# A change to a kernel

A Trainium2 kernel in Tile. Each change is traced through the code before it is run; then its result is given, and at the end why.

## The inputs

From the reference program:

~~~python
D_MODEL = 1024
BATCH = 1
SEQ = 2048
DEPTH = 1
N_MIXERS = 4
EXPAND = 2
EXP_WIDTH = EXPAND * D_MODEL
CHUNK = 128
GM_HEADS = 8
GM_HEAD_DIM = EXP_WIDTH // GM_HEADS
CONV_WIDTH = 31
SHORT_CONV_WIDTH = 3
POOL_WINDOWS = (2, 4, 8, 16)
POOL_GROUP = EXP_WIDTH // len(POOL_WINDOWS)
EPS = 1e-6
N_GM = (DEPTH + 3) // N_MIXERS
N_CV = (DEPTH + 2) // N_MIXERS
N_SC = (DEPTH + 1) // N_MIXERS
N_PL = DEPTH // N_MIXERS
kernel_name = "hybrid_interleaved_conv_pool_gmlp_encoder"
_first_inputs = setup_inputs
_narrow_inputs = setup_inputs
~~~

The reference program's inputs, by name, type and shape:

~~~text
x: float32 [1, 2048, 1024]
c: float32 [1, 1024]
norm_g: float32 [1, 1024]
ada_w: float32 [1, 1024, 3072]
ada_b: float32 [1, 3072]
gm_w_in: float32 [1, 1024, 6144]
gm_ln_g: float32 [1, 2048]
gm_ln_b: float32 [1, 2048]
gm_sp_w: float32 [1, 8, 128, 128]
gm_sp_b: float32 [1, 8, 128]
gm_w_out: float32 [1, 2048, 1024]
cv_w_in: float32 [0, 1024, 6144]
cv_dw_w: float32 [0, 31, 2048]
cv_dw_b: float32 [0, 2048]
cv_ln_g: float32 [0, 2048]
cv_ln_b: float32 [0, 2048]
cv_w_out: float32 [0, 2048, 1024]
sc_w_in: float32 [0, 1024, 8192]
sc_conv_w: float32 [0, 3, 2048]
sc_w_out: float32 [0, 2048, 1024]
pl_w_in: float32 [0, 1024, 4096]
pl_w: float32 [0, 4, 512, 512]
pl_b: float32 [0, 4, 512]
pl_scale: float32 [0, 2048]
pl_w_out: float32 [0, 2048, 1024]
final_g: float32 [1024]
~~~

## The kernel

This version passes the check below.

~~~python
from contextlib import ExitStack
import concourse.bass as bass
import concourse.tile as tile
from concourse import mybir
from concourse.masks import make_identity
from concourse._compat import with_exitstack
F32 = mybir.dt.float32
F32R = mybir.dt.float32r
BF16 = mybir.dt.bfloat16
AF = mybir.ActivationFunctionType
ALU = mybir.AluOpType
PSUM = bass.MemoryType.PSUM
DRAM = bass.MemoryType.DRAM
P = 128
EPS = 1e-6
@with_exitstack
def kernel_body(
    ctx: ExitStack,
    tc: tile.TileContext,
    x: bass.AP,
    c: bass.AP,
    norm_g: bass.AP,
    ada_w: bass.AP,
    ada_b: bass.AP,
    w_in: bass.AP,
    ln_g: bass.AP,
    ln_b: bass.AP,
    sp_w: bass.AP,
    sp_b: bass.AP,
    w_out: bass.AP,
    final_g: bass.AP,
    out: bass.AP,
):
    nc = tc.nc
    T, D = x.shape
    E = w_out.shape[0]
    H = sp_w.shape[0]
    NB = 2
    TB = T // NB
    HT = TB // 2
    NCH = TB // P
    KD = D // P
    KH = KD // 2
    KE = E // P
    FU = E // H
    FB = 512
    NDB = D // FB
    const = ctx.enter_context(tc.tile_pool(name="const", bufs=1))
    spool = ctx.enter_context(tc.tile_pool(name="spool", bufs=1))
    wraw = ctx.enter_context(tc.tile_pool(name="wraw", bufs=2))
    whp = ctx.enter_context(tc.tile_pool(name="whp", bufs=4))
    wlp = ctx.enter_context(tc.tile_pool(name="wlp", bufs=4))
    cp = ctx.enter_context(tc.tile_pool(name="cp", bufs=15))
    small = ctx.enter_context(tc.tile_pool(name="small", bufs=2))
    acc = ctx.enter_context(tc.tile_pool(name="acc", bufs=6, space=PSUM))
    aux = ctx.enter_context(tc.tile_pool(name="aux", bufs=2, space=PSUM))
    dram = ctx.enter_context(tc.tile_pool(name="dram", bufs=1, space=DRAM))
    def acc_bank(name):
        return acc.tile([P, 512], F32, tag="acc", name=name)
    def aux_bank(name):
        return aux.tile([P, 512], F32, tag="aux", name=name)
    v_dram = [dram.tile([P, NCH, FU], F32, name=f"v_dram{j}") for j in range(H)]
    g_dram = [[dram.tile([P, TB], F32, name=f"g_dram{b}_{e}") for e in range(KE)] for b in range(NB)]
    h_dram = [dram.tile([P, TB], F32, name=f"h_dram{k}") for k in range(KD)]
    gate_dram = dram.tile([1, D], F32, name="gate_dram")
    addt_dram = dram.tile([P, KE, P], F32, name="addt_dram")
    ident = const.tile([P, P], F32, name="ident")
    make_identity(nc, ident)
    ones = const.tile([P, P], F32, name="ones")
    nc.vector.memset(ones, 1.0)
    mhalf = const.tile([P, NCH], F32, name="mhalf")
    nc.vector.memset(mhalf, -0.5)
    mscale = const.tile([P, KD], F32, name="mscale")
    mshift = const.tile([P, KD], F32, name="mshift")
    c_act = const.tile([P, KD], F32, name="c_act")
    lncols = const.tile([P, 2 * KE], F32, name="lncols")
    R_LG, R_LB = 0, KE
    spT = const.tile([P, H, P], F32, name="spT")
    wq = {
        "v": w_in[:, E:2 * E].rearrange("(k p) f -> p k f", p=P),
        "u": w_in[:, 0:E].rearrange("(k p) f -> p k f", p=P),
        "z": w_in[:, 2 * E:3 * E].rearrange("(k p) f -> p k f", p=P),
    }
    ada_v = ada_w.rearrange("(k p) n -> p k n", p=P)
    def rstd_of(ss, n, name):
        r = small.tile([P, n], F32, tag="rstd", name=name)
        m = small.tile([P, n], F32, tag="rstd_in", name=name + "_m")
        nc.vector.tensor_scalar(m, ss, 1.0 / D, EPS, op0=ALU.mult, op1=ALU.add)
        nc.gpsimd.tensor_tensor(r, m, mhalf[:, :n], op=ALU.pow)
        return r
    def normalize_x(xt, name):
        sq = c_tile(f"sq_{name}", (P, D), BF16)
        ss = small.tile([P, 1], F32, tag="ss", name=f"ss_{name}")
        nc.scalar.activation(sq, xt, AF.Square, accum_out=ss)
        r = rstd_of(ss, 1, f"r_{name}")
        nc.vector.tensor_scalar(xt, xt, r, None, op0=ALU.mult)
    def split(hi, lo, src):
        nc.scalar.activation(hi, src, AF.Copy)
        nc.vector.tensor_tensor(lo, src, hi.bitcast(F32), op=ALU.subtract)
    def split_w(src, name, shape=(P, KH, P)):
        hi = whp.tile(list(shape), F32R, tag="hi", name=f"hi_{name}")
        lo = wlp.tile(list(shape), F32R, tag="lo", name=f"lo_{name}")
        split(hi, lo, src)
        return hi, lo
    def mm3(ps, sh, sl, mh, ml, first, last):
        nc.tensor.matmul(ps, lhsT=sh, rhs=mh, start=first, stop=False)
        nc.tensor.matmul(ps, lhsT=sh, rhs=ml, start=False, stop=False)
        nc.tensor.matmul(ps, lhsT=sl, rhs=mh, start=False, stop=last)
    def c_tile(name, shape=(P, HT), dt=F32):
        return cp.tile(list(shape), dt, tag="c", name=name)
    A11, A12, A22, S1, S2, S3, S4 = range(7)
    S = [[None] * KH for _ in range(7)]
    def s_slot(i, k, part, dt, name, shape=(P, HT)):
        return spool.tile(list(shape), dt, tag=f"s{part}{i}_{k}", name=name)
    def put(b, i, k, src):
        hi = s_slot(i, k, "h", F32R, f"sh_{b}_{i}_{k}")
        lo = s_slot(i, k, "l", F32R, f"sl_{b}_{i}_{k}")
        split(hi, lo, src)
        S[i][k] = (hi, lo)
    def comb(b, i, k, p, q, op, t=None):
        if t is None:
            t = c_tile(f"st_{b}_{i}_{k}")
        nc.vector.tensor_tensor(t, p, q, op=op)
        put(b, i, k, t)
        return t
    R_C, R_G, R_SH, R_SC, NR = 0, KD, 2 * KD, 3 * KD, 4 * KD
    NF = 6
    def mod_load(j):
        aw = wraw.tile([P, 2, KD, P], F32, tag="raw", name=f"aw_{j}")
        for s in range(2):
            nc.sync.dma_start(aw[:, s], ada_v[:, :, s * D + j * P:s * D + (j + 1) * P])
        return aw
    def mod_block(cols, j, aw):
        am = s_slot(A22, j % KH, "hl"[j // KH], F32, f"am_{j}", (P, 2, 2, P))
        for k in range(KD):
            a = am[:, k % 2]
            if k < 2:
                nc.vector.tensor_scalar(a, aw[:, :, k, :], c_act[:, k:k + 1], None, op0=ALU.mult)
            else:
                nc.vector.scalar_tensor_tensor(
                    a, aw[:, :, k, :], c_act[:, k:k + 1], a, op0=ALU.mult, op1=ALU.add
                )
        pm = aux_bank(f"pm_{j}")
        for s in range(2):
            for i in range(2):
                nc.tensor.matmul(
                    pm[:, s:s + 1], lhsT=am[:, i, s, :], rhs=ones[:, 0:1],
                    start=i == 0, stop=i == 1,
                )
        nc.vector.tensor_tensor(
            mscale[:, j:j + 1], pm[:, 1:2], cols[:, R_SC + j:R_SC + j + 1], op=ALU.add
        )
        nc.vector.tensor_scalar(
            mscale[:, j:j + 1], mscale[:, j:j + 1], 1.0, cols[:, R_G + j:R_G + j + 1],
            op0=ALU.add, op1=ALU.mult,
        )
        nc.vector.tensor_tensor(
            mshift[:, j:j + 1], pm[:, 0:1], cols[:, R_SH + j:R_SH + j + 1], op=ALU.add
        )
    def modulate(out, src, k):
        nc.scalar.activation(
            out, src, AF.Identity, bias=mshift[:, k:k + 1], scale=mscale[:, k:k + 1]
        )
    def load_half(pool, m):
        tiles = []
        for ch in range(HT // P):
            xt = pool.tile([P, D], F32, tag="x", name=f"x_{m}_{ch}", bufs=4)
            t0 = m * HT + ch * P
            nc.sync.dma_start(xt, x[t0:t0 + P, :])
            tiles.append(xt)
        return tiles
    def transpose_half(tiles, m, k, bank):
        ps = bank(f"psx_{m}_{k}")
        for ch, xt in enumerate(tiles):
            nc.tensor.transpose(ps[:, ch * P:(ch + 1) * P], xt[:, k * P:(k + 1) * P], ident)
        return ps
    def first_load(k):
        src = w_in[k * P:(k + 1) * P, E:E + NF * FU].rearrange("p (j f) -> p j f", f=FU)
        pieces = []
        for i, (j0, j1) in enumerate(((0, 4), (4, NF))):
            raw = s_slot(S1 if k < KH else S2, k % KH, "hl"[i], F32, f"wf_{k}_{i}", (P, j1 - j0, P))
            nc.sync.dma_start(raw, src[:, j0:j1, 0:P])
            pieces.append(raw)
        return pieces
    def first_split(k, pieces):
        ws = []
        for i, raw in enumerate(pieces):
            n = raw.shape[1]
            hi = whp.tile([P, n, P], F32R, tag="hi", name=f"hi_wf_{k}_{i}")
            lo = wlp.tile([P, n, P], F32R, tag="lo", name=f"lo_wf_{k}_{i}")
            nc.scalar.activation(hi, raw, AF.Copy)
            nc.gpsimd.tensor_tensor(lo, raw, hi.bitcast(F32), op=ALU.subtract)
            ws += [(hi[:, j, :], lo[:, j, :]) for j in range(n)]
        return ws
    class Unit:
        def __init__(self, b, kind, j):
            self.b, self.kind, self.j = b, kind, j
            self.name = f"{b}_{kind}_{j}"
            self.c1 = self.c11 = self.u2 = self.raw = None
            self.func = AF.Silu if kind == "z" else AF.Gelu_apprx_tanh
        def load(self):
            raw = wraw.tile([P, KD, FU], F32, tag="raw", name=f"raw_{self.name}")
            nc.sync.dma_start(raw, wq[self.kind][:, :, self.j * FU:(self.j + 1) * FU])
            self.raw = raw
            self.b11, self.b12 = raw[:, 0:KH, 0:P], raw[:, 0:KH, P:FU]
            self.b21, self.b22 = raw[:, KH:KD, 0:P], raw[:, KH:KD, P:FU]
        def prod(self, i, w, name):
            hi, lo = w
            ps = acc_bank(f"{name}_{self.name}")
            for k in range(KH):
                mm3(ps, hi[:, k, :], lo[:, k, :], *S[i][k], k == 0, k == KH - 1)
            return ps
        def tile(self, name):
            return c_tile(f"{name}_{self.name}")
        def finish(self, t):
            nc.scalar.activation(t, t, self.func)
        def add(self, ps, t, out=None):
            nc.vector.tensor_tensor(t if out is None else out, ps, t, op=ALU.add)
        def p1(self, ps=None):
            if ps is None:
                w = split_w(self.b11, f"b11_{self.name}")
                ps = self.prod(A11, w, "p1")
            self.c1 = self.tile("c1")
            nc.scalar.activation(self.c1, ps, AF.Copy)
        def t1(self):
            nc.vector.tensor_tensor(self.b11, self.b12, self.b11, op=ALU.subtract)
        def p5(self):
            n = self.name
            w = split_w(self.b11, f"t1_{n}")
            nc.vector.tensor_tensor(self.b11, self.b22, self.b11, op=ALU.subtract)
            self.ps5 = self.prod(S1, w, "p5")
        def p6(self):
            n = self.name
            w = split_w(self.b11, f"t2_{n}")
            nc.vector.tensor_tensor(self.b11, self.b21, self.b11, op=ALU.subtract)
            nc.vector.tensor_tensor(self.b12, self.b22, self.b12, op=ALU.subtract)
            ps = self.prod(S2, w, "p6")
            if self.c11 is None:
                self.u2 = self.tile("u2")
            else:
                self.u2 = self.c1
            self.u4 = self.tile("u4")
            self.add(ps, self.c1, self.u2)
            self.add(self.ps5, self.u2, self.u4)
        def p3(self):
            w = split_w(self.b22, f"b22_{self.name}")
            ps = self.prod(S4, w, "p3")
            self.c12 = self.tile("c12")
            self.add(ps, self.u4, self.c12)
            self.finish(self.c12)
        def p7(self):
            w = split_w(self.b12, f"t3_{self.name}")
            ps = self.prod(S3, w, "p7")
            self.add(ps, self.u4)
            self.finish(self.u4)
            self.add(ps, self.u2)
        def p4(self):
            w = split_w(self.b11, f"t4_{self.name}")
            ps = self.prod(A22, w, "p4")
            self.add(ps, self.u2)
            self.finish(self.u2)
        def p2(self, ps=None):
            if ps is None:
                w = split_w(self.b21, f"b21_{self.name}")
                ps = self.prod(A12, w, "p2")
            self.c11 = self.tile("c11") if self.u2 is None else self.c1
            self.add(ps, self.c1, self.c11)
            self.finish(self.c11)
        def parts(self):
            return {(0, 0): self.c11, (0, 1): self.c12, (1, 0): self.u2, (1, 1): self.u4}
    def after_v(u, m, f, ct, stats):
        n = f"{u.name}_{m}_{f}"
        ps = aux_bank(f"psv_{n}")
        for i in range(HT // P):
            nc.tensor.transpose(ps[:, i * P:(i + 1) * P], ct[:, i * P:(i + 1) * P], ident)
        vt = c_tile(f"vt_{n}", (P, HT // P, P))
        nc.scalar.activation(vt, ps.rearrange("p (i f) -> p i f", f=P), AF.Copy)
        c0 = m * (HT // P)
        for i in range(HT // P):
            nc.vector.bn_stats(stats[:, c0 + i, 2 * u.j + f, :], vt[:, i, :])
        nc.sync.dma_start(
            v_dram[u.j][:, c0:c0 + HT // P, f * P:(f + 1) * P], vt
        )
    def load_v(b, j, mv, lr):
        vt = vp.tile([P, NCH, FU], F32, tag="v", name=f"vn_{b}_{j}")
        nc.sync.dma_start(vt, v_dram[j])
        for ch in range(NCH):
            nc.vector.tensor_scalar(
                vt[:, ch, :], vt[:, ch, :], mv[:, ch, 0:1], lr[:, ch:ch + 1],
                op0=ALU.subtract, op1=ALU.mult,
            )
        at = vp.tile([P, 2, P], F32, tag="at", name=f"at_{b}_{j}")
        nc.sync.dma_start(at, addt_dram[:, 2 * j:2 * j + 2, :])
        return vt, at
    def after_u(u, vt, at):
        for m in range(2):
            for f in range(2):
                cb = 2 * u.j + f
                pm = aux_bank(f"pmix_{u.name}_{m}_{f}")
                for i in range(NCH // 2):
                    nc.tensor.matmul(
                        pm[:, i * P:(i + 1) * P],
                        lhsT=vt[:, m * (NCH // 2) + i, f * P:(f + 1) * P], rhs=spT[:, u.j, :],
                        start=True, stop=True,
                    )
                t = c_tile(f"t_{u.name}_{m}_{f}", (P, NCH // 2, P))
                nc.vector.scalar_tensor_tensor(
                    t, pm.rearrange("p (n t) -> p n t", t=P), lncols[:, R_LG + cb:R_LG + cb + 1],
                    at[:, f:f + 1, :].broadcast_to([P, NCH // 2, P]), op0=ALU.mult, op1=ALU.add,
                )
                ct = u.parts()[m, f]
                nc.vector.tensor_tensor(ct, ct, t.rearrange("p n t -> p (n t)"), op=ALU.mult)
    def after_z(u, uu):
        for f in range(2):
            for m in range(2):
                ct = u.parts()[m, f]
                nc.vector.tensor_tensor(ct, uu.parts()[m, f], ct, op=ALU.mult)
                nc.sync.dma_start(g_dram[u.b][2 * u.j + f][:, m * HT:(m + 1) * HT], ct)
    def prepare_ln():
        lrows = c_tile("lrows", (P, P))
        nc.sync.dma_start(lrows[0:KE, :], ln_g.rearrange("o (k p) -> (o k) p", p=P))
        nc.sync.dma_start(lrows[KE:2 * KE, :], ln_b.rearrange("o (k p) -> (o k) p", p=P))
        ps = aux_bank("ps_lrows")
        nc.tensor.transpose(ps[:, :2 * KE], lrows[:2 * KE, :], ident[:2 * KE, :2 * KE])
        nc.vector.tensor_copy(lncols, ps[:, :2 * KE])
    def prepare_spatial(g):
        sp_sb = c_tile(f"sp_sb_{g}", (P, 4, P))
        nc.sync.dma_start(sp_sb, sp_w[4 * g:4 * g + 4].rearrange("h p q -> p h q"))
        spb = c_tile(f"spb_{g}", (P, 4, P))
        nc.sync.dma_start(
            spb,
            sp_b[4 * g:4 * g + 4].rearrange("(o h) p -> o h p", o=1).broadcast_to([P, 4, P]),
        )
        ps = aux_bank(f"ps_sp_{g}")
        for i in range(4):
            nc.tensor.transpose(ps[:, i * P:(i + 1) * P], sp_sb[:, i, :], ident)
        nc.vector.tensor_copy(
            spT[:, 4 * g:4 * g + 4, :], ps.rearrange("p (h q) -> p h q", q=P)
        )
        ps = aux_bank(f"ps_rs_{g}")
        nc.tensor.matmul(ps, lhsT=ones, rhs=spT[:, 4 * g:4 * g + 4, :], start=True, stop=True)
        at = vp.tile([P, 4, 2, P], F32, tag="v", name=f"addt_{g}")
        for i in range(4):
            for f in range(2):
                cb = (4 * g + i) * 2 + f
                nc.vector.scalar_tensor_tensor(
                    at[:, i, f, :], ps[:, i * P:(i + 1) * P],
                    lncols[:, R_LB + cb:R_LB + cb + 1], spb[:, i, :],
                    op0=ALU.mult, op1=ALU.add,
                )
        nc.sync.dma_start(
            addt_dram[:, 8 * g:8 * g + 8, :], at.rearrange("p h f q -> p (h f) q")
        )
    def prepare_gate():
        gm = vp.tile([P, D], F32, tag="v", name="gm")
        for k2 in range(KD // 2):
            gw = wraw.tile([P, 2, D], F32, tag="raw", name=f"gw_{k2}")
            nc.sync.dma_start(gw, ada_v[:, 2 * k2:2 * k2 + 2, 2 * D:3 * D])
            for i in range(2):
                k = 2 * k2 + i
                if k == 0:
                    nc.vector.tensor_scalar(gm, gw[:, 0, :], c_act[:, 0:1], None, op0=ALU.mult)
                else:
                    nc.vector.scalar_tensor_tensor(
                        gm, gw[:, i, :], c_act[:, k:k + 1], gm, op0=ALU.mult, op1=ALU.add
                    )
        grow = vp.tile([P, D], F32, tag="v", name="grow")
        nc.sync.dma_start(grow[0:1, :], ada_b[:, 2 * D:3 * D])
        for b in range(NDB):
            ps = aux_bank(f"ps_gate_{b}")
            sl = slice(b * FB, (b + 1) * FB)
            nc.tensor.matmul(ps, lhsT=ones, rhs=gm[:, sl], start=True, stop=True)
            nc.vector.tensor_tensor(grow[0:1, sl], ps[0:1, :], grow[0:1, sl], op=ALU.add)
        nc.sync.dma_start(gate_dram, grow[0:1, :])
    def prepare_h(tp):
        xt = vp.tile([P, 2, D], F32, tag="v", name=f"x_1_{tp}")
        t0 = TB + tp * 2 * P
        nc.sync.dma_start(xt, x[t0:t0 + 2 * P, :].rearrange("(i p) d -> p i d", p=P))
        for i in range(2):
            normalize_x(xt[:, i, :], f"1_{tp}_{i}")
        for k2 in range(KD // 2):
            ps = aux_bank(f"psh_{tp}_{k2}")
            ht = c_tile(f"ht_{tp}_{k2}", (P, 2, 2 * P))
            for kk in range(2):
                k = 2 * k2 + kk
                for i in range(2):
                    nc.tensor.transpose(
                        ps[:, (2 * kk + i) * P:(2 * kk + i + 1) * P],
                        xt[:, i, k * P:(k + 1) * P], ident,
                    )
            for kk in range(2):
                k = 2 * k2 + kk
                modulate(ht[:, kk, :], ps[:, 2 * kk * P:2 * (kk + 1) * P], k)
                nc.sync.dma_start(h_dram[k][:, tp * 2 * P:(tp + 1) * 2 * P], ht[:, kk, :])
    stats = const.tile([P, NCH, KE, 6], F32, name="stats")
    mv = const.tile([P, NCH, 2], F32, name="mv")
    lm = const.tile([P, NCH], F32, name="lm")
    lr = const.tile([P, NCH], F32, name="lr")
    def layer_norm():
        for ch in range(NCH):
            nc.vector.bn_aggr(mv[:, ch, :], stats[:, ch])
        nc.vector.tensor_scalar(lm, mv[:, :, 1], EPS, None, op0=ALU.add)
        nc.gpsimd.tensor_tensor(lr, lm, mhalf, op=ALU.pow)
    for b in range(NB):
        order = range(H) if b else [*range(NF, H), *range(NF)]
        units = [Unit(b, "v", j) for j in order]
        for j in range(H):
            units += [Unit(b, "u", j), Unit(b, "z", j)]
        done = set()
        def after_c11(u):
            after_v(u, 0, 0, u.c11, stats)
            done.add((u.j, 0, 0))
        if b == 0:
            with tc.tile_pool(name="start", bufs=1) as st:
                rows = st.tile([P, P], F32, name="rows")
                nc.sync.dma_start(rows[R_C:R_C + KD, :], c.rearrange("o (k p) -> (o k) p", p=P))
                nc.sync.dma_start(
                    rows[R_G:R_G + KD, :], norm_g.rearrange("o (k p) -> (o k) p", p=P)
                )
                nc.sync.dma_start(
                    rows[R_SH:R_SH + 2 * KD, :],
                    ada_b[:, 0:2 * D].rearrange("o (k p) -> (o k) p", p=P),
                )
                cols = st.tile([P, NR], F32, name="cols")
                ps_r = aux_bank("ps_rows")
                nc.tensor.transpose(ps_r[:, :NR], rows[:NR, :], ident[:NR, :NR])
                nc.scalar.activation(c_act, ps_r[:, R_C:R_C + KD], AF.Silu)
                nc.vector.tensor_copy(cols, ps_r[:, :NR])
                aw = mod_load(0)
                xh = load_half(st, 0)
                wf = first_load(0)
                mod_block(cols, 0, aw)
                for ch, xt in enumerate(xh):
                    normalize_x(xt, f"0_{ch}")
                a1, first, firsts = [], [], units[H - NF:H]
                for k in range(KD):
                    ps = transpose_half(xh, 0, k, acc_bank if k < 5 else aux_bank)
                    t = s_slot(S4, k % KH, "hl"[k // KH], F32, f"a1_{k}")
                    nc.scalar.activation(t, ps, AF.Copy)
                    a1.append(t)
                x2 = load_half(st, 1)
                for ch, xt in enumerate(x2):
                    normalize_x(xt, f"0_{4 + ch}")
                for k in range(KD):
                    if k:
                        mod_block(cols, k, aw)
                    if k + 1 < KD:
                        aw = mod_load(k + 1)
                    modulate(a1[k], a1[k], k)
                    i = A11 if k < KH else A12
                    put(0, i, k % KH, a1[k])
                    ws = first_split(k, wf)
                    if k + 1 < KD:
                        wf = first_load(k + 1)
                    for j in range(NF):
                        if k % KH == 0:
                            if k:
                                firsts[j].p1(first[j])
                                first[j] = acc_bank(f"p2_{j}")
                            else:
                                first.append(acc_bank(f"p1_{j}"))
                        mm3(
                            first[j], *ws[j], *S[i][k % KH], k % KH == 0, k % KH == KH - 1
                        )
                for j in range(NF):
                    firsts[j].p2(first[j])
                    if j:
                        after_c11(firsts[j - 1])
                a2 = {}
                for k in range(KH):
                    for kk in (k, k + KH):
                        ps = transpose_half(x2, 1, kk, aux_bank)
                        a2[kk] = s_slot(S3, k, "hl"[kk // KH], F32, f"a2_{kk}")
                        modulate(a2[kk], ps, kk)
                    put(0, A22, k, a2[k + KH])
                for u in units[:H - NF]:
                    u.load()
                    u.p1()
                    u.t1()
                    u.p2()
                after_c11(firsts[-1])
                tmp = [st.tile([P, HT], F32, tag="st", name=f"st_{k}", bufs=KH) for k in range(KH)]
                for k in range(KH):
                    comb(0, S1, k, a2[k], a2[k + KH], ALU.add, tmp[k])
                for k in range(KH):
                    comb(0, S2, k, tmp[k], a1[k], ALU.subtract, tmp[k])
                for k in range(KH):
                    comb(0, S3, k, a1[k], a2[k], ALU.subtract)
                for k in range(KH):
                    comb(0, S4, k, a1[k + KH], tmp[k], ALU.subtract, tmp[k])
        scope = ExitStack()
        vp = scope.enter_context(tc.tile_pool(name=f"vp{b}", bufs=2))
        heads = {}
        def after(i):
            u = units[i]
            if u.kind == "v":
                for (m, f), ct in u.parts().items():
                    if (u.j, m, f) not in done:
                        after_v(u, m, f, ct, stats)
                if b == 0:
                    if i == 0:
                        prepare_ln()
                    elif i < 3:
                        prepare_spatial(i - 1)
                    elif i < 7:
                        prepare_h(i - 3)
                    else:
                        prepare_gate()
                if i == H - 1:
                    layer_norm()
                    heads[0] = load_v(b, 0, mv, lr)
            elif u.kind == "u":
                after_u(u, *heads.pop(u.j))
                if u.j + 1 < H:
                    heads[u.j + 1] = load_v(b, u.j + 1, mv, lr)
                else:
                    scope.close()
            else:
                after_z(u, units[i - 1])
        for i, u in enumerate(units):
            if u.c1 is None:
                u.load()
                u.p1()
                u.t1()
            elif u.raw is None:
                u.load()
                u.t1()
            u.p5()
            u.p6()
            u.p3()
            if i:
                after(i - 1)
            u.p7()
            u.p4()
            if u.c11 is None:
                u.p2()
        after(len(units) - 1)
        with tc.tile_pool(name=f"out{b}", bufs=1) as op:
            gate = op.tile([P, D], F32, name=f"gate_{b}")
            nc.sync.dma_start(gate, gate_dram.broadcast_to([P, D]))
            fg = op.tile([P, D], F32, name=f"fg_{b}")
            nc.sync.dma_start(fg, final_g.rearrange("(o d) -> o d", o=1).broadcast_to([P, D]))
            for q in range(2):
                po = {}
                for ch in range(HT // P):
                    for db in range(NDB):
                        n = f"po_{b}_{q}_{ch}_{db}"
                        po[ch, db] = acc_bank(n) if len(po) < 6 else aux_bank(n)
                for e in range(KE):
                    n = f"{b}_{q}_{e}"
                    wr = op.tile([P, D], F32, tag="wr", name=f"wr_{n}", bufs=2)
                    nc.sync.dma_start(wr, w_out[e * P:(e + 1) * P, :])
                    gr = c_tile(f"gr_{n}")
                    nc.sync.dma_start(gr, g_dram[b][e][:, q * HT:(q + 1) * HT])
                    gh = c_tile(f"gh_{n}", dt=F32R)
                    gl = c_tile(f"gl_{n}", dt=F32R)
                    split(gh, gl, gr)
                    ws = [
                        split_w(wr[:, db * FB:(db + 1) * FB], f"o{db}_{n}", (P, FB))
                        for db in range(NDB)
                    ]
                    for ch in range(HT // P):
                        cs = slice(ch * P, (ch + 1) * P)
                        for db in range(NDB):
                            mm3(po[ch, db], gh[:, cs], gl[:, cs], *ws[db], e == 0, e == KE - 1)
                    if b + 1 < NB and e % 8 == 3:
                        k = 2 * q + e // 8
                        at = wraw.tile([P, 2, 2, HT], F32, tag="raw", name=f"a_{k}")
                        for i in range(2):
                            nc.sync.dma_start(
                                at[:, i].rearrange("p m t -> p (m t)"), h_dram[k + i * KH]
                            )
                        a11, a21, a12, a22 = at[:, 0, 0], at[:, 0, 1], at[:, 1, 0], at[:, 1, 1]
                        put(1, A11, k, a11)
                        s1 = comb(1, S1, k, a21, a22, ALU.add)
                        s2 = comb(1, S2, k, s1, a11, ALU.subtract)
                        comb(1, S4, k, a12, s2, ALU.subtract)
                        put(1, A12, k, a12)
                        comb(1, S3, k, a11, a21, ALU.subtract)
                        put(1, A22, k, a22)
                for ch in range(HT // P):
                    t0 = b * TB + q * HT + ch * P
                    y = op.tile([P, D], F32, tag="y", name=f"y_{b}_{q}_{ch}", bufs=2)
                    nc.sync.dma_start(y, x[t0:t0 + P, :])
                    for db in range(NDB):
                        sl = slice(db * FB, (db + 1) * FB)
                        t = c_tile(f"yt_{b}_{q}_{ch}_{db}")
                        nc.vector.tensor_tensor(t, po[ch, db], gate[:, sl], op=ALU.mult)
                        nc.vector.tensor_tensor(y[:, sl], y[:, sl], t, op=ALU.add)
                    sq = c_tile(f"sqy_{b}_{q}_{ch}", (P, D), BF16)
                    ss = small.tile([P, 1], F32, tag="ss", name=f"ssy_{b}_{q}_{ch}")
                    nc.scalar.activation(sq, y, AF.Square, accum_out=ss)
                    r = rstd_of(ss, 1, f"ry_{b}_{q}_{ch}")
                    nc.vector.scalar_tensor_tensor(y, y, r, fg, op0=ALU.mult, op1=ALU.mult)
                    nc.sync.dma_start(out[t0:t0 + P, :], y)
_INS = [
    "x", "c", "norm_g", "ada_w", "ada_b", "gm_w_in", "gm_ln_g", "gm_ln_b",
    "gm_sp_w", "gm_sp_b", "gm_w_out", "final_g",
]
def kernel(**inputs):
    import numpy as _np
    import concourse.bacc as _bacc
    import concourse.tile as _tile
    from concourse import mybir as _mybir
    from concourse.bass_utils import run_bass_kernel_spmd as _run
    nc = _bacc.Bacc("TRN2", target_bir_lowering=False, num_devices=1)
    arrays, args = {}, []
    for name in _INS:
        a = _np.asarray(inputs[name])
        if name in ("x", "ada_w", "gm_w_in", "gm_sp_w", "gm_sp_b", "gm_w_out"):
            a = a.reshape(a.shape[1:])
        a = _np.ascontiguousarray(a)
        arrays[f"in_{name}_dram"] = a
        args.append(
            nc.dram_tensor(
                f"in_{name}_dram", a.shape, _mybir.dt.from_np(a.dtype), kind="ExternalInput"
            ).ap()
        )
    shape = arrays["in_x_dram"].shape
    args.append(
        nc.dram_tensor("out_dram", shape, _mybir.dt.float32, kind="ExternalOutput").ap()
    )
    with _tile.TileContext(nc) as tc:
        kernel_body(tc, *args)
    r = _run(nc, [arrays], core_ids=[0])
    return r.results[0]["out_dram"].reshape((1, *shape))
~~~

## The check

Each version is built for the chip and then run in the instruction-level simulator with its race detector on. The run must end, and the outputs must be finite and agree with the reference within bounds. A version can fail by a data race, a semaphore race, a deadlock, NaN or inf, wrong values, a read of memory that it has not written, or a refusal by the build. The simulator fills memory that was never written with NaN and refuses most reads of bytes that still belong to an earlier tile. Tile gives a tile its slot at its first write; tiles of one tag take their slots in the order in which the code first writes them, while other ready work may be reordered; a deadlock over slots is found when the kernel is built.

## Change 1, to the kernel above

~~~diff
--- before.py
+++ after.py
@@ -88,12 +88,15 @@
         nc.vector.tensor_scalar(m, ss, 1.0 / D, EPS, op0=ALU.mult, op1=ALU.add)
         nc.gpsimd.tensor_tensor(r, m, mhalf[:, :n], op=ALU.pow)
         return r
-    def normalize_x(xt, name):
+    def normalize_x(xt, name, on_act=False):
         sq = c_tile(f"sq_{name}", (P, D), BF16)
         ss = small.tile([P, 1], F32, tag="ss", name=f"ss_{name}")
         nc.scalar.activation(sq, xt, AF.Square, accum_out=ss)
         r = rstd_of(ss, 1, f"r_{name}")
-        nc.vector.tensor_scalar(xt, xt, r, None, op0=ALU.mult)
+        if on_act:
+            nc.scalar.activation(xt, xt, AF.Copy, scale=r)
+        else:
+            nc.vector.tensor_scalar(xt, xt, r, None, op0=ALU.mult)
     def split(hi, lo, src):
         nc.scalar.activation(hi, src, AF.Copy)
         nc.vector.tensor_tensor(lo, src, hi.bitcast(F32), op=ALU.subtract)
@@ -125,8 +128,11 @@
         return t
     R_C, R_G, R_SH, R_SC, NR = 0, KD, 2 * KD, 3 * KD, 4 * KD
     NF = 6
-    def mod_load(j):
-        aw = wraw.tile([P, 2, KD, P], F32, tag="raw", name=f"aw_{j}")
+    def mod_load(pool, j):
+        if j % 3 == 2:
+            aw = pool.tile([P, 2, KD, P], F32, tag="aw", name=f"aw_{j}")
+        else:
+            aw = wraw.tile([P, 2, KD, P], F32, tag="raw", name=f"aw_{j}")
         for s in range(2):
             nc.sync.dma_start(aw[:, s], ada_v[:, :, s * D + j * P:s * D + (j + 1) * P])
         return aw
@@ -196,7 +202,7 @@
         def __init__(self, b, kind, j):
             self.b, self.kind, self.j = b, kind, j
             self.name = f"{b}_{kind}_{j}"
-            self.c1 = self.c11 = self.u2 = self.raw = None
+            self.c1 = self.c11 = self.c12 = self.u2 = self.raw = None
             self.func = AF.Silu if kind == "z" else AF.Gelu_apprx_tanh
         def load(self):
             raw = wraw.tile([P, KD, FU], F32, tag="raw", name=f"raw_{self.name}")
@@ -251,8 +257,9 @@
         def p7(self):
             w = split_w(self.b12, f"t3_{self.name}")
             ps = self.prod(S3, w, "p7")
-            self.add(ps, self.u4)
-            self.finish(self.u4)
+            self.c22 = self.tile("c22") if self.c12 is None else self.u4
+            self.add(ps, self.u4, self.c22)
+            self.finish(self.c22)
             self.add(ps, self.u2)
         def p4(self):
             w = split_w(self.b11, f"t4_{self.name}")
@@ -267,7 +274,7 @@
             self.add(ps, self.c1, self.c11)
             self.finish(self.c11)
         def parts(self):
-            return {(0, 0): self.c11, (0, 1): self.c12, (1, 0): self.u2, (1, 1): self.u4}
+            return {(0, 0): self.c11, (0, 1): self.c12, (1, 0): self.u2, (1, 1): self.c22}
     def after_v(u, m, f, ct, stats):
         n = f"{u.name}_{m}_{f}"
         ps = aux_bank(f"psv_{n}")
@@ -426,32 +433,43 @@
                 nc.tensor.transpose(ps_r[:, :NR], rows[:NR, :], ident[:NR, :NR])
                 nc.scalar.activation(c_act, ps_r[:, R_C:R_C + KD], AF.Silu)
                 nc.vector.tensor_copy(cols, ps_r[:, :NR])
-                aw = mod_load(0)
                 xh = load_half(st, 0)
-                wf = first_load(0)
-                mod_block(cols, 0, aw)
+                aws = {0: mod_load(st, 0)}
+                wf = {0: first_load(0)}
+                for k in (1, 2):
+                    aws[k] = mod_load(st, k)
+                    wf[k] = first_load(k)
                 for ch, xt in enumerate(xh):
                     normalize_x(xt, f"0_{ch}")
+                mod_block(cols, 0, aws[0])
                 a1, first, firsts = [], [], units[H - NF:H]
-                for k in range(KD):
+                def take_a1(k):
                     ps = transpose_half(xh, 0, k, acc_bank if k < 5 else aux_bank)
                     t = s_slot(S4, k % KH, "hl"[k // KH], F32, f"a1_{k}")
-                    nc.scalar.activation(t, ps, AF.Copy)
+                    if k == 0:
+                        modulate(t, ps, k)
+                    elif k % 2:
+                        nc.vector.tensor_copy(t, ps)
+                    else:
+                        nc.scalar.activation(t, ps, AF.Copy)
                     a1.append(t)
-                x2 = load_half(st, 1)
-                for ch, xt in enumerate(x2):
-                    normalize_x(xt, f"0_{4 + ch}")
                 for k in range(KD):
+                    take_a1(k)
+                for k in range(KD):
+                    if k + 1 < KD:
+                        mod_block(cols, k + 1, aws[k + 1])
+                    if k + 3 < KD:
+                        aws[k + 3] = mod_load(st, k + 3)
+                        wf[k + 3] = first_load(k + 3)
+                    if k == 4:
+                        x2 = load_half(st, 1)
+                        for u in units[:H - NF]:
+                            u.load()
                     if k:
-                        mod_block(cols, k, aw)
-                    if k + 1 < KD:
-                        aw = mod_load(k + 1)
-                    modulate(a1[k], a1[k], k)
+                        modulate(a1[k], a1[k], k)
                     i = A11 if k < KH else A12
                     put(0, i, k % KH, a1[k])
-                    ws = first_split(k, wf)
-                    if k + 1 < KD:
-                        wf = first_load(k + 1)
+                    ws = first_split(k, wf[k])
                     for j in range(NF):
                         if k % KH == 0:
                             if k:
@@ -462,32 +480,36 @@
                         mm3(
                             first[j], *ws[j], *S[i][k % KH], k % KH == 0, k % KH == KH - 1
                         )
-                for j in range(NF):
+                    if k == 5:
+                        for ch, xt in enumerate(x2):
+                            normalize_x(xt, f"0_{4 + ch}", True)
+                a2 = {}
+                for j, u in enumerate(units[:H - NF]):
+                    firsts[2 * j].p2(first[2 * j])
+                    firsts[2 * j + 1].p2(first[2 * j + 1])
+                    u.p1()
+                    u.t1()
+                    u.p2()
+                for j in range(2 * (H - NF), NF):
                     firsts[j].p2(first[j])
-                    if j:
-                        after_c11(firsts[j - 1])
-                a2 = {}
+                for j in range(3):
+                    after_c11(firsts[j])
+                tmp = [c_tile(f"st_{k}") for k in range(KH)]
                 for k in range(KH):
                     for kk in (k, k + KH):
                         ps = transpose_half(x2, 1, kk, aux_bank)
                         a2[kk] = s_slot(S3, k, "hl"[kk // KH], F32, f"a2_{kk}")
                         modulate(a2[kk], ps, kk)
-                    put(0, A22, k, a2[k + KH])
-                for u in units[:H - NF]:
-                    u.load()
-                    u.p1()
-                    u.t1()
-                    u.p2()
-                after_c11(firsts[-1])
-                tmp = [st.tile([P, HT], F32, tag="st", name=f"st_{k}", bufs=KH) for k in range(KH)]
-                for k in range(KH):
                     comb(0, S1, k, a2[k], a2[k + KH], ALU.add, tmp[k])
                 for k in range(KH):
                     comb(0, S2, k, tmp[k], a1[k], ALU.subtract, tmp[k])
                 for k in range(KH):
+                    put(0, A22, k, a2[k + KH])
                     comb(0, S3, k, a1[k], a2[k], ALU.subtract)
                 for k in range(KH):
                     comb(0, S4, k, a1[k + KH], tmp[k], ALU.subtract, tmp[k])
+                for j in range(3, NF):
+                    after_c11(firsts[j])
         scope = ExitStack()
         vp = scope.enter_context(tc.tile_pool(name=f"vp{b}", bufs=2))
         heads = {}
@@ -527,11 +549,18 @@
                 u.t1()
             u.p5()
             u.p6()
-            u.p3()
-            if i:
-                after(i - 1)
-            u.p7()
-            u.p4()
+            if b == 0 and i < 2:
+                u.p7()
+                u.p4()
+                u.p3()
+                if i:
+                    after(i - 1)
+            else:
+                u.p3()
+                if i:
+                    after(i - 1)
+                u.p7()
+                u.p4()
             if u.c11 is None:
                 u.p2()
         after(len(units) - 1)
~~~

### Trace

1. The hunks in order.
 - `normalize_x` gains `on_act`: the scaling may run as a ScalarE Copy with `scale=r`.
 - `mod_load(pool, j)`: for j = 2, 5 the tile comes from pool `st`, tag "aw", one slot; otherwise from `wraw` "raw", two slots.
 - `Unit`: `c12` starts as None; `p7` makes a new "c" tile `c22` when `c12` is None; `parts()` returns `c22`.
 - Start block: loads prefetched three deep, `take_a1`, `x2` and the unit loads moved to k = 4, the normalisation of `x2` after k = 5, p1/p2 interleaved, `tmp` in tag "c", the `after_c11` calls split 3 and 3.
 - Main loop: units 0 and 1 of b = 0 run p7, p4, p3.

2. Sizes. D=1024, T=2048, TB=1024, HT=512, NCH=8, KD=8, KH=4, KE=16, H=8, FU=256. A "c" slot is 2 KiB, 15 slots; a "raw" slot is 8 KiB. Pool `st` formerly held rows 512 B, cols 128 B, "x" 4×4 KiB and "st" 4×2 KiB. Now "st" is gone and "aw" of 8 KiB replaces it: 8192 = 8192. The space total does not change.

3. ScalarE Copy with a per-partition `scale=r`, F32 [P,1] in SBUF, in place. The Trainium skill's ScalarE page states scale and bias may each be an immediate or a `[128,1]` pointer. Copy with no bias given means a zero immediate. Is `r` still live? Tag "rstd" has two slots, and the release waits for the readers. Legal, and the values agree.

4. "raw" order: aw_0, aw_1, (aw_2 in st), then in the loop aw_3 at k=0, aw_4 at k=1, (aw_5 at k=2, in st), aw_6 at k=3, aw_7 at k=4, then units[0:2] loads (order is v6, v7, v0..v5, so H-NF=2).
 - aw_3 needs aw_0 released: `mod_block(0)` is written before it.
 - aw_4 at k=1 needs aw_1's: `mod_block(cols, 1)` at k=0.
 - aw_5 needs aw_2's slot: `mod_block(2)` at k=1, before k=2.
 - aw_6 at k=3 needs aw_3: `mod_block(3)` at k=2.
 - aw_7 at k=4 needs aw_4: `mod_block(4)` at k=3.
 - v6's load at k=4 needs aw_6: `mod_block(6)` comes at k=5, later in the code. v7's needs aw_7: `mod_block(7)` at k=6.
 Does a load waiting for a later-written reader deadlock? `mod_block(6)` needs only aw_6, whose DMA precedes, so the dependency is acyclic unless the wait holds the sync queue ahead of something that `mod_block(6)` or (7) needs.

5. What sits on the sync queue after v6's load at k=4? wf[7] was issued earlier in that same iteration (k+3=7), as were aw_7 and `x2`. No DMA follows until `after_c11`. The block at k=5 therefore needs nothing behind that queue. `x2` itself takes the "x" slots of xh, whose last readers are the transposes in `take_a1`, all written before the loop. Closed.

6. `first_load` slots: S1 for k<4, S2 for k≥4, parts h and l, indices k%4; each slot is used once in the prologue. wf_k_0 is 4×128×4 = 2 KiB and wf_k_1 is 1 KiB. The next tenants are `comb(0,S1,...)` and `comb(0,S2,...)`, written after all splits. `am_j` uses A22 slots j%4, "hl"[j//4], 8 distinct, with A22's `put` later. Its last readers are the matmuls into pm. No early reuse.

7. A1: k=0 is modulated directly from PSUM, so mshift/mscale column 0 must precede it: `mod_block(cols, 0, aws[0])` stands before `take_a1`. For k>0, `modulate(a1[k], a1[k], k)` at iteration k follows `mod_block(k)` written at iteration k-1. k=0 is skipped by `if k:`. Every column is modulated once. Odd k copy PSUM on VectorE to SBUF, which is legal.

8. PSUM. `take_a1` uses acc for k=0..4 and aux for 5..7, with aux before it holding ps_rows and pm_0. Then acc `p1_0..5` take six banks after those five are released. At k=4 `firsts[j].p1(first[j])` copies and `p2_j` takes a new acc bank. The acc order is: p1_0..5, p2_0..5, then for unit v6 `prod` p1, p2, and so on. In the new loop `firsts[0].p2`, `firsts[1].p2` release two banks, then u.p1 takes p1's bank and u.p2 another: p1_v6 takes p2_0's, p2_v6 takes p2_1's. For j=1, p2_2 and p2_3 are released, then two more. Then firsts[4], [5]. Each need is met by an earlier written reader.

9. aux inside the loop carries pm_1..7, each released by VectorE readers. Later psv and psx. pm accumulates columns 0 and 1 separately, s=0 complete before s=1 starts, so a `start` clearing the bank's bits breaks neither group. Unchanged code.

10. "hi"/"lo" tags, 4 slots each: per k two pieces are used. v6.p1 and so on take slots after the matmuls. These tiles have sizes up to 2 KiB and the order follows the use. Closed.

11. "c" ring, 15 slots, in written order.
 - sq_0_0..3 are short-lived. At k=4, c1 of firsts: six held. At k=5, sq_0_4..7: short-lived, total 10 at most.
 - p2 of the firsts: `c11` is `self.c1` or a new tile? `self.tile("c11") if self.u2 is None`: u2 is None, so a new c11; c1 is kept until p6. Six firsts then hold 12, but v6, v7 add c1 and c11 each: 4. Total 16 against 15 slots. 

12. Does c11_f5 find a slot? Held then: c1 of f0..f5 (6), c11 of f0..f4 (5), c1 and c11 of v6 and v7 (4), exactly 15. The only escape is `after_c11(firsts[0])`, whose transposes read c11_f0 into an aux bank and need no "c" tile. Reordering of ready work allows them, so c11_f0's slot can pass to c11_f5. psv_1 does the same for c11_f1, whose slot goes to vt_f0. vt_f0, f1, f2 then pass in turn, each freed after `bn_stats` and its DMA. Step 11's count alone is therefore not fatal.

13. Does `tmp` find four slots? Before tmp the holders are c1 ×8, c11 of v6 and v7, and c11 of f3, f4, f5: 13. tmp[0] and tmp[1] fill 15. tmp[2] and tmp[3] need two releases. The eight psx banks drain through `modulate(a2[kk], ps, kk)` into fresh S3 slots, with no "c" tile. Then psv_f3 and psv_f4 can take both aux banks early, and their transposes free c11_f3 and c11_f4. At best tmp[2] and tmp[3] go there. Holders now: 8 + 2 + c11_f5 + tmp ×4 = 15.

14. The next "c" tile in written order is S3's, from `comb(0, S3, k, a1[k], a2[k], ALU.subtract)` with t None, so `t = c_tile(f"st_{b}_{i}_{k}")`. Which of the 15 can be released before it?
 - c11_f5: its transposes need psv_f5, a third aux bank. psv_f3 and psv_f4 hold both, and each is evacuated only by the Copy into vt, a "c" tile first written after the S3 tiles.
 - tmp[k]: its last use is `comb(0, S4, ...)`, whose `put` needs slot "sh6_k". That slot holds a1[k], still to be read by the S3 comb that is waiting.
 - c1 of the eight units: read in p6 by `self.add(ps, self.c1, self.u2)`. p6 is after the start block and, for the six firsts, `self.u2 = self.c1` keeps the slot; v6 and v7 have c11 set too, so theirs persists as well.
 - c11 of v6 and v7: read by `after_v` in `after(0)` and `after(1)`, whose aux banks follow psv_f5.
 No holder can go. The old code ran all six `after_c11` calls before the combs and kept tmp in `st`, so 8 + 2 + 1 slots sufficed.

15. The rest, briefly. p7 before p3 for i < 2: `self.c22` is a new tile because c12 is None; p3 then adds ps to u4, not overwritten, into c12, so values hold. p6's `b11`, `b12` rewrites precede p7 and p4. For later units c22 aliases u4 as before.

16. Weighing: the operands are legal and the values agree on paper, but tag "c" needs a sixteenth slot at the first S3 tile on every schedule, even the most favourable one. The cycle is: S3 tile waits for tmp or c11_f5; tmp waits for S4's put, which waits for a1[0], which waits for the S3 comb; c11_f5 waits for an aux bank, which waits for vt_f3, which waits behind the S3 tiles. The forecast is a slot deadlock, expected to be found when the kernel is built.

Verdict before the run: it deadlocks (chance of passing: 6 in 100).

### Result

The version deadlocked.

~~~text
DeadlockException: Deadlock detected!
Tile psv_0_v_5_0_0_1085 (needed by I-1086, InstMatmult from kernel.py::282) is waiting for a slot of tag 'aux' of pool 'aux' (bufs=2); all of that tag's slots are held by psv_0_v_3_0_0_1061, psv_0_v_4_0_0_1073.
Tile st_0_5_0_1005 (needed by I-1006, InstTensorTensor from kernel.py::126) is waiting for a slot of tag 'c' of pool 'cp' (bufs=15); all of that tag's slots are held by c11_0_v_5_862, c11_0_v_6_810, c11_0_v_7_856, c1_0_v_0_572, c1_0_v_1_578, c1_0_v_2_584, c1_0_v_3_590, c1_0_v_4_596, c1_0_v_5_602, c1_0_v_6_790, c1_0_v_7_836, st_0_901, st_1_902, st_2_903, st_3_904.
Tile sh_0_6_0_1042 (needed by I-1044, InstActivation from kernel.py::101) is waiting for a slot of tag 'sh6_0' of pool 'spool' (bufs=1); all of that tag's slots are held by a1_0_247.
Tile sh_0_6_1_1047 (needed by I-1049, InstActivation from kernel.py::101) is waiting for a slot of tag 'sh6_1' of pool 'spool' (bufs=1); all of that tag's slots are held by a1_1_254.
Tile sh_0_6_2_1052 (needed by I-1054, InstActivation from kernel.py::101) is waiting for a slot of tag 'sh6_2' of pool 'spool' (bufs=1); all of that tag's slots are held by a1_2_261.
Tile sh_0_6_3_1057 (needed by I-1059, InstActivation from kernel.py::101) is waiting for a slot of tag 'sh6_3' of pool 'spool' (bufs=1); all of that tag's slots are held by a1_3_268.
Tile hi_t2_0_v_7_1219 (needed by I-1221, InstActivation from kernel.py::101) is waiting for a slot of tag 'hi' of pool 'whp' (bufs=4); all of that tag's slots are held by hi_b22_0_v_6_1181, hi_t1_0_v_7_1201, hi_t3_0_v_6_1141, hi_t4_0_v_6_1162.
Tile raw_0_v_1_1527 (needed by I-1528, InstDMACopy from kernel.py::209) is waiting for a slot of tag 'raw' of pool 'wraw' (bufs=2); all of that tag's slots are held by raw_0_v_0_1355, raw_0_v_7_557.
If the tiles on a line above must be live at the same time, raise bufs= for their tag or give some of them another tag.
  line 652, in kernel: with _tile.TileContext(nc) as tc:
~~~

## Trying a fix

Step 14 found it: `st_0_5_0_1005` waits on the fifteen `c` holders, four being `st_901` to `st_904`; `psv_0_v_5_0_0_1085` and `sh_0_6_0_1042` close the cycle. `tmp` needs storage outside `c`; tag `aw`, idle after `mod_block(5)`, has exactly its 8192 bytes.

~~~diff
--- before.py
+++ after.py
@@ -495,5 +495,6 @@
                 for j in range(3):
                     after_c11(firsts[j])
-                tmp = [c_tile(f"st_{k}") for k in range(KH)]
+                tmp_all = st.tile([P, KH, HT], F32, tag="aw", name="tmp_all")
+                tmp = [tmp_all[:, k, :] for k in range(KH)]
                 for k in range(KH):
                     for kk in (k, k + KH):
~~~

Before S3, `c` then holds eight c1, c11 of v6 and v7, and three c11 of the firsts: 13 of 15, and each S3 tile frees after its split. `tmp_all` follows `aw_5`, whose readers end in iteration 4, adding no bytes. Main-loop risk: v7's `c22` and `c12` bring the count to exactly 15, but u4 frees at p3's add. The untried ScalarE scaling remains a small risk; a pass is likely. Chance of passing: 88 in 100.

The patched version passed the check.

The run agrees with the forecast of a pass. The patched version was not run on a chip. The patch cures the fault and keeps the change, except that `tmp` leaves tag `c`; its price is one `tmp_all` tile, so all four buffers wait for `aw_5`'s release and free their slot together. The paragraph before the patch misnames four holders as "`st_901` to `st_904`": the message has `st_0_901` to `st_3_904`. The untried ScalarE scaling passed only as part of the whole.

## Why change 1 failed

The rule, from the check's statement, is that tiles of one tag are first written in code order, so a waiting S3 tile also holds back every later `c` tile, the last three `vt` tiles included. Before the change, the `st` tag of pool `st` had four slots of its own for these buffers, and all six `after_c11` calls were written ahead of the combs. No scratch buffer then occupied a `c` slot while it waited for an S4 comb.

On a chip. The build stops while the instructions are being ordered, so no program exists and nothing reaches a chip.

The trace in hindsight. The trace's forecast was right, and by the real cause. Steps 13 and 14 decided it, and the message lists the fifteen holders they counted.

One false statement, in step 5: "No DMA follows until `after_c11`". The loop `for u in units[:H - NF]: u.load()` issues v7's load after v6's. The step's conclusion stands, since the block at k = 5 needs neither load.

The result bears out step 12: the last `c11` did get a slot, so the count of 16 in step 11 was not itself the failure. The patched version keeps the other changes (`on_act`, the prefetch, p7 before p3) and passes, so together they meet the check; no run tested any of them alone.

To carry over. When scratch tiles move into a shared tag, or the readers of other tiles of that tag move later, count the slots held at each later first write in code order, and follow each holder's release through the other tags it waits on.
